# A change to a kernel

A Trainium2 kernel in Tile. Each change is traced through the code before it is run; then its result is given, and at the end why.

## The inputs

From the reference program:

~~~python
D_MODEL = 1024
BATCH = 1
SEQ = 1024
DEPTH = 2
DEC_BATCH = 8
DEC_SEQ = 8
PAST_LEN = 8192
PAGE_SIZE = 128
N_MIXERS = 2
N_S5_LAYERS = (DEPTH + 1) // 2
N_RWKV_LAYERS = DEPTH // 2
S5_GROUP = 16
S5_GROUPS = D_MODEL // S5_GROUP
S5_STATE = 64
RWKV_HEAD = 64
RWKV_HEADS = D_MODEL // RWKV_HEAD
DECAY_LORA = 64
AAA_LORA = 64
MV_LORA = 32
GATE_LORA = 128
RWKV_GN_EPS = 64e-5
MEM_TOKENS = 256
XA_HEADS = 4
XA_HEAD_DIM = D_MODEL // XA_HEADS
D_FF = 4 * D_MODEL
LN_EPS = 1e-5
DEEPNORM_ALPHA = (2.0 * DEPTH) ** 0.25
DEEPNORM_BETA = (8.0 * DEPTH) ** -0.25
kernel_name = "s5_rwkv7_memxattn_deepnorm_step"
~~~

The reference program's inputs, by name, type and shape:

~~~text
x_prompt: float32 [1, 1024, 1024]
x_sample: float32 [8, 8, 1024]
mem_prompt: float32 [1, 256, 1024]
cache_mem_k: float32 [2, 8, 256, 4, 256]
cache_mem_v: float32 [2, 8, 256, 4, 256]
state_s5_re: float32 [1, 8, 64, 64]
state_s5_im: float32 [1, 8, 64, 64]
state_rwkv: float32 [1, 8, 16, 64, 64]
state_shift: float32 [1, 8, 1024]
ln_g: float32 [2, 3, 1024]
ln_b: float32 [2, 3, 1024]
s5_a_re: float32 [1, 64, 64]
s5_a_im: float32 [1, 64, 64]
s5_log_dt: float32 [1, 64]
s5_b_re: float32 [1, 64, 64, 16]
s5_b_im: float32 [1, 64, 64, 16]
s5_c_re: float32 [1, 64, 16, 64]
s5_c_im: float32 [1, 64, 16, 64]
s5_d: float32 [1, 1024]
s5_w_glu_v: float32 [1, 1024, 1024]
s5_w_glu_g: float32 [1, 1024, 1024]
rwkv_mu: float32 [1, 6, 1024]
rwkv_w_r: float32 [1, 1024, 1024]
rwkv_w_k: float32 [1, 1024, 1024]
rwkv_w_v: float32 [1, 1024, 1024]
rwkv_w_o: float32 [1, 1024, 1024]
rwkv_w0: float32 [1, 1024]
rwkv_w1: float32 [1, 1024, 64]
rwkv_w2: float32 [1, 64, 1024]
rwkv_a0: float32 [1, 1024]
rwkv_a1: float32 [1, 1024, 64]
rwkv_a2: float32 [1, 64, 1024]
rwkv_v0: float32 [0, 1024]
rwkv_v1: float32 [0, 1024, 32]
rwkv_v2: float32 [0, 32, 1024]
rwkv_g1: float32 [1, 1024, 128]
rwkv_g2: float32 [1, 128, 1024]
rwkv_k_k: float32 [1, 1024]
rwkv_k_a: float32 [1, 1024]
rwkv_r_k: float32 [1, 16, 64]
rwkv_lnx_g: float32 [1, 1024]
rwkv_lnx_b: float32 [1, 1024]
xa_w_q: float32 [2, 1024, 1024]
xa_w_k: float32 [2, 1024, 1024]
xa_w_v: float32 [2, 1024, 1024]
xa_w_o: float32 [2, 1024, 1024]
mlp_w1: float32 [2, 1024, 4096]
mlp_w2: float32 [2, 4096, 1024]
~~~

## The kernel

This version passes the check below. Parts that the changes do not touch are left out, as marked.

~~~python
import math
from contextlib import ExitStack
import concourse.bass as bass
import concourse.tile as tile
from concourse import mybir
from concourse.masks import make_identity
F32 = mybir.dt.float32
F32R = mybir.dt.float32r
I32 = mybir.dt.int32
AF = mybir.ActivationFunctionType
ALU = mybir.AluOpType
AX = mybir.AxisListType
PSUM = bass.MemoryType.PSUM
# ... lines 14 to 22 left out
class Parts:
    def __init__(s, t):
        s.t, s.o = t, 0
    def tile(s, shape, dtype, name):
        n = math.prod(shape[1:])
        t = s.t[:, s.o:s.o + n]
        s.o += n
        names = "abcd"[:len(shape) - 1]
        return t.rearrange(f"p ({' '.join(names)}) -> p {' '.join(names)}", **dict(zip(names, shape[1:])))
    def seek(s, o):
        s.o = o
class Net:
    def __init__(s, nc, tc, I, O):
        s.nc, s.tc, s.I, s.O = nc, tc, I, O
# ... lines 37 to 39 left out
    def mul(s, e, out, a, b):
        e.tensor_tensor(out=out, in0=a, in1=b, op=ALU.mult)
    def add(s, e, out, a, b):
        e.tensor_tensor(out=out, in0=a, in1=b, op=ALU.add)
    def sub(s, e, out, a, b):
        e.tensor_tensor(out=out, in0=a, in1=b, op=ALU.subtract)
    def mm(s, out, lhsT, rhs, start=True, stop=True, **k):
        s.lastmm = s.t.matmul(out=out, lhsT=lhsT, rhs=rhs, start=start, stop=stop, **k)
    def mm3(s, ps, wh, wl, xh, xl, first, last):
        s.mm(ps, wh, xh, first, False)
        s.mm(ps, wh, xl, False, False)
        s.mm(ps, wl, xh, False, last)
    def split(s, src, hi, lo, elo=None):
        s.a.copy(out=hi, in_=src)
        s.lastlo = (elo or s.v).tensor_tensor(out=lo, in0=src, in1=hi.bitcast(F32), op=ALU.subtract)
    def wtile(s, src, e=None, cols=1024, rows=128):
        raw = s.raw.tile([128, 1024], F32, name="raw")[:rows, :cols]
        s.load = s.d.dma_start(out=raw, in_=src)
        hi, lo = (s.even(s.wp, 1024, n)[:rows, :cols] for n in ("wh", "wl"))
        s.a.copy(out=hi, in_=raw)
        s.lastlo = (e or s.g).tensor_tensor(out=lo, in0=raw, in1=hi.bitcast(F32), op=ALU.subtract)
# ... lines 61 to 86 left out
    def consts(s, pool):
        nc = s.nc
        s.ident = pool.tile([128, 128], F32, name="ident")
        make_identity(nc, s.ident)
# ... lines 91 to 96 left out
    def cmul(s, pool, orr, oi, ar, ai, br, bi, e=None, nm="c"):
# ... lines 98 to 103 left out
        t1 = view(pool.tile([128, 512], F32, name=nm + "m1", tag=nm + "m1"))
        t2 = view(pool.tile([128, 512], F32, name=nm + "m2", tag=nm + "m2"))
        s.mul(e, t1, ar, br)
        s.mul(e, t2, ai, bi)
        t3 = view(pool.tile([128, 512], F32, name=nm + "m3", tag=nm + "m3"))
        t4 = view(pool.tile([128, 512], F32, name=nm + "m4", tag=nm + "m4"))
        s.mul(e, t3, ar, bi)
        s.mul(e, t4, ai, br)
        s.sub(e, orr, t1, t2)
        s.add(e, oi, t3, t4)
    def rnd(s, out, x, scale):
        v = s.v
        v.tensor_scalar(out=out, in0=x, scalar1=scale, scalar2=None, op0=ALU.mult)
        v.tensor_scalar(out=out, in0=out, scalar1=MAGIC, scalar2=None, op0=ALU.add)
        v.tensor_scalar(out=out, in0=out, scalar1=MAGIC, scalar2=None, op0=ALU.subtract)
    def horner(s, out, r, cs, first):
        s.v.tensor_scalar(out=out, in0=r, scalar1=first, scalar2=None, op0=ALU.mult)
        for c in cs:
            s.v.scalar_tensor_tensor(out=out, in0=out, scalar=c, in1=r, op0=ALU.add, op1=ALU.mult)
    def expx(s, P, out, x):
# ... lines 124 to 130 left out
        v.scalar_tensor_tensor(out=r, in0=k, scalar=-0.693359375, in1=x2, op0=ALU.mult, op1=ALU.add)
        v.scalar_tensor_tensor(out=r, in0=k, scalar=2.12194440e-4, in1=r, op0=ALU.mult, op1=ALU.add)
        s.horner(out, r, [1 / 720, 1 / 120, 1 / 24, 1 / 6, 0.5, 1.0], 1 / 5040)
        v.tensor_scalar(out=out, in0=out, scalar1=1.0, scalar2=None, op0=ALU.add)
        v.tensor_scalar(out=k, in0=k, scalar1=127.0, scalar2=8388608.0, op0=ALU.add, op1=ALU.mult)
        v.tensor_copy(out=ki, in_=k)
        s.mul(v, out, out, ki.bitcast(F32))
    def sincos(s, P, sn, cs, x):
# ... lines 139 to 142 left out
        for c in C2PI:
            v.scalar_tensor_tensor(out=r, in0=k, scalar=-c / 4, in1=src, op0=ALU.mult, op1=ALU.add)
# ... lines 145 to 147 left out
        v.scalar_tensor_tensor(out=ps, in0=ps, scalar=1.0, in1=r, op0=ALU.add, op1=ALU.mult)
# ... lines 149 to 151 left out
        v.scalar_tensor_tensor(out=k, in0=q, scalar=-4.0, in1=k, op0=ALU.mult, op1=ALU.add)
        v.scalar_tensor_tensor(out=q, in0=k, scalar=-1.0, in1=k, op0=ALU.mult, op1=ALU.max)
        kc, ks = r, r2
        v.tensor_scalar(out=kc, in0=q, scalar1=-1.0, scalar2=1.0, op0=ALU.mult, op1=ALU.add)
        v.tensor_scalar(out=ks, in0=q, scalar1=-1.0, scalar2=2.0, op0=ALU.mult, op1=ALU.add)
# ... lines 157 to 162 left out
        s.sub(v, cs, k, q)
    def unit(s, P, c, sn):
# ... lines 165 to 169 left out
        v.tensor_scalar(out=q, in0=q, scalar1=-0.5, scalar2=1.5, op0=ALU.mult, op1=ALU.add)
        s.mul(v, c, c, q)
        s.mul(v, sn, sn, q)
    def s5_setup(s, P, sm):
# ... lines 174 to 176 left out
        def T(nm):
            return (P if nm in ("mag8", "fre", "fim") else sm).tile([128, 64], F32, name=nm)
        dt, x1, ang = T("dt"), T("x1"), T("ang")
        s.expx(sm, dt, ldt)
# ... lines 181 to 183 left out
        s.expx(sm, mag, x1)
# ... lines 185 to 188 left out
        s.sincos(sm, un_s, un_c, ang)
        er, ei = sm.tile([128, 9, 64], F32, name="er"), sm.tile([128, 9, 64], F32, name="ei")
# ... lines 191 to 194 left out
        def bc(t, m, n=64):
            return t.unsqueeze(1).to_broadcast([128, m, n])
        def T2(nm):
            return sm.tile([128, 32], F32, name=nm)
        for m in (1, 2, 4):
            s.cmul(sm, er[:, m + 1:2 * m + 1], ei[:, m + 1:2 * m + 1], er[:, 1:m + 1], ei[:, 1:m + 1],
                   bc(er[:, m], m), bc(ei[:, m], m), g, "p")
        den, t1, nre = T("den"), T("t1_"), T("nre")
        s.fre, s.fim = T("fre"), T("fim")
        s.mul(v, den, lre, lre)
        s.mul(g, t1, lim, lim)
        s.add(v, den, den, t1)
        v.reciprocal(out=den, in_=den)
        g.tensor_scalar(out=nre, in0=er[:, 1], scalar1=-1.0, scalar2=0.0, op0=ALU.add, op1=ALU.add)
        s.mul(g, s.fre, nre, lre)
        s.mul(g, t1, ei[:, 1], lim)
        s.add(g, s.fre, s.fre, t1)
        s.mul(g, s.fre, s.fre, den)
        s.mul(g, s.fim, ei[:, 1], lre)
        s.mul(g, t1, nre, lim)
        s.sub(g, s.fim, s.fim, t1)
        s.mul(g, s.fim, s.fim, den)
# ... lines 217 to 222 left out
        a.copy(out=s.e8, in_=er[:, 8])
        a.activation(out=s.i8[0:64], in_=ei[0:64, 8], func=AF.Copy, scale=-1.0)
        a.copy(out=s.i8[64:128], in_=ei[64:128, 8])
# ... lines 226 to 230 left out
                              in_=src[r].rearrange("p (b h i) -> p b h i", h=2, i=2)[:, :, h])
        for i in range(3):
            c2, s2 = T2(f"uc{i}"), T2(f"us{i}")
            s.cmul(sm, c2, s2, uc, us, uc, us)
            uc, us = c2, s2
        s.unit(sm, uc, us)
        s.loC, s.loS = P.tile([128, 16, 32], F32, name="loC"), P.tile([128, 16, 32], F32, name="loS")
        s.hiC, s.hiS = P.tile([128, 8, 32], F32, name="hiC"), P.tile([128, 8, 32], F32, name="hiS")
        for C, S in ((s.loC, s.loS), (s.hiC, s.hiS)):
            v.memset(C[:, 0], 1.0)
            v.memset(S[:, 0], 0.0)
        v.tensor_copy(out=s.loC[:, 1], in_=uc)
        v.tensor_copy(out=s.loS[:, 1], in_=us)
        def doubled(C, S, n):
            m = 1
            while 2 * m < n:
                lo, hi = m + 1, 2 * m + 1
                s.cmul(sm, C[:, lo:hi], S[:, lo:hi], C[:, 1:m + 1], S[:, 1:m + 1], bc(C[:, m], m, 32), bc(S[:, m], m, 32))
                m *= 2
                if 2 * m >= n and hi < n:
                    c = n - hi
                    s.cmul(sm, C[:, hi:n], S[:, hi:n], C[:, 1:c + 1], S[:, 1:c + 1], bc(C[:, m], c, 32), bc(S[:, m], c, 32))
        doubled(s.loC, s.loS, 16)
# ... lines 254 to 293 stand in the diff
            return x_.unsqueeze(2).to_broadcast([128, 4, n, 16])
        CA = s.uca.tile([128, 4, 9, 16], F32, name="CA")
        m2 = tb().rearrange("p (g t c) -> p g t c", g=4, c=16)
        s.mul(g, CA, ch(cr, 9), tab(s.P1, 9))
        s.mul(g, m2, ch(ci, 9), tab(s.P2, 9))
        s.add(g, CA, CA, m2)
        bx = tb()[:, :512].rearrange("p (g t c) -> p g t c", g=4, c=16)
# ... lines 301 to 320 stand in the diff
        kv = Kd.rearrange("(q c) t -> c q t", q=4)
        for j in range(8):
            s.d.dma_start(out=T[(7 - j) * 16:(8 - j) * 16, :, 16 * j:128], in_=kv[0:16, :, 0:128 - 16 * j])
        def hl(tile_, hi):
            r = tile_[:, :, 2 * b:2 * b + 2].rearrange("p n g -> p g n")
            return (r.unsqueeze(3) if hi else r.unsqueeze(2)).to_broadcast([128, 2, 8, 16])
        def t2():
            return tb()[:, :256].rearrange("p (g h l) -> p g h l", g=2, l=16)
        c2, s2, r1, r2 = t2(), t2(), t2(), t2()
        s.mul(v, c2, hl(s.hiC, 1), hl(s.loC, 0))
        s.mul(g, r1, hl(s.hiS, 1), hl(s.loS, 0))
        s.sub(v, c2, c2, r1)
        s.mul(v, s2, hl(s.hiS, 1), hl(s.loC, 0))
        s.mul(g, r2, hl(s.hiC, 1), hl(s.loS, 0))
        s.add(v, s2, s2, r2)
        C2, S2 = (B.tile([128, 4, 128], F32, name=n) for n in ("C2", "S2"))
        for src, dst in ((c2, C2), (s2, S2)):
            src = src.rearrange("p g h l -> p g (h l)")
            for i in range(2):
                for h in range(2):
                    a.activation(out=dst[64 * h:64 * h + 64, 2 * i:2 * i + 2], in_=src[64 * i:64 * i + 64], func=AF.Copy,
                                 scale=-1.0 if h and dst is S2 else 1.0)
        return U, CA, BM, T, C2, S2
    def s5_batch(s, B, b, U, CA, BM, T, C2, S2):
        v, a, g, t = s.v, s.a, s.g, s.t
        g0 = 4 * b
        G = slice(g0, g0 + 4)
        W = B.tile([128, 4, 128], F32, name="W")
        Vs = B.tile([128, 4, 128], F32, name="Vs")
        v.memset(W[:, :, 0:1], 0.0)
        for h in range(2):
            pv = s.pss(272).rearrange("p (g n) -> p g n", g=2)
            for q in range(2):
                s.mm(pv[:, q], BM[:, 2 * h + q], U[:, 2 * h + q])
            hs = slice(2 * h, 2 * h + 2)
            a.copy(out=Vs[0:64, hs, 1:128], in_=pv[64:128, :, 0:127])
            a.copy(out=Vs[64:128, hs, 1:128], in_=pv[0:64, :, 0:127])
            a.copy(out=s.VL[:, g0 + 2 * h:g0 + 2 * h + 2], in_=pv[:, :, 127:136])
            s.mul(v, W[:, hs, 1:128], C2[:, hs, 1:128], pv[:, :, 0:127])
        s.mul(g, Vs[:, :, 1:128], Vs[:, :, 1:128], S2[:, :, 1:128])
        s.add(v, W[:, :, 1:128], W[:, :, 1:128], Vs[:, :, 1:128])
        Gt = B.tile([128, 4, 128], F32, name="Gt")
        for q in range(4):
            v.tensor_tensor_scan(out=Gt[:, q], data0=s.mag8[:, g0 + q:g0 + q + 1].to_broadcast([128, 128]), data1=W[:, q],
                                 initial=0.0, op0=ALU.mult, op1=ALU.add)
        Gs = Vs
        a.copy(out=Gs[0:64], in_=Gt[64:128])
        a.copy(out=Gs[64:128], in_=Gt[0:64])
        H = B.tile([128, 4, 136], F32, name="H")
# ... lines 370 to 376 stand in the diff
        a = s.a
        Ys = B.tile([128, 4, 136], F32, name="Ys")
        for h in range(2):
            py = s.psg(272).rearrange("p (g n) -> p g n", g=2)
            for q in range(2):
                gg = 2 * h + q
                s.mm(py[:, q], CA[:, gg, 1:9].rearrange("p t c -> p (t c)"), H[:, gg], True, False)
                s.mm(py[:, q], T[:, gg], U[:, gg], False, True)
            a.copy(out=Ys[:, 2 * h:2 * h + 2], in_=py)
        Yd = dr.tile([128, 4, 136], F32, name="Yd")
        s.d.dma_start(out=Yd, in_=Ys)
        return Yd
    def s5_gather(s, B, k, yd, X):
        Y = B.tile([128, 8, 136], F32, name="Yg", bufs=1)
        for h in range(2):
            s.d.dma_start(out=Y[64 * h:64 * h + 64], in_=yd[h].rearrange("(j c) g n -> (c g) j n", c=16))
        z = B.tile([128, TT], F32, name="z", bufs=1)
        s.a.activation(out=z.rearrange("p (n j) -> p n j", j=8), in_=Y.rearrange("p j n -> p n j"),
                       func=AF.Gelu_apprx_tanh)
        s.split(z, X[0][:, k], X[1][:, k], (s.g, s.v)[k % 2])
    def s5_final(s, P):
        v, a, g = s.v, s.a, s.g
        hs = P.tile([128, 64, 9], F32, name="hls")
        a.copy(out=hs[0:64], in_=s.HL[64:128])
        a.copy(out=hs[64:128], in_=s.HL[0:64])
        s.mul(v, s.HL, s.HL, s.e8.unsqueeze(2).to_broadcast([128, 64, 9]))
        s.mul(g, hs, hs, s.i8.unsqueeze(2).to_broadcast([128, 64, 9]))
        s.add(v, s.VL, s.VL, s.HL)
        s.add(v, s.VL, s.VL, hs)
        s.d.dma_start(out=s.O["s5"], in_=s.VL)
    def s5(s, x, X, filler):
# ... lines 408 to 413 stand in the diff
                for _ in range(8):
                    next(filler)
                s.s5_setup(P, sm)
            B = es.enter_context(tc.tile_pool(reuse_waits="tile", name="s5b", bufs=2))
            s.uca = es.enter_context(tc.tile_pool(reuse_waits="tile", name="s5u", bufs=4))
            Tt = [P.tile([128, 4, 128], F32, name=f"T{i}") for i in range(4)]
            for i in range(4):
                s.g.memset(Tt[i], 0.0)
            tabs, todo, yd = {0: s.s5_tables(B, 0, Tt, dr), 1: s.s5_tables(B, 1, Tt, dr)}, {}, []
            for b in range(17):
                if b < 16:
                    todo[b] = s.s5_batch(B, b, *tabs.pop(b))
                if b < 14:
                    tabs[b + 2] = s.s5_tables(B, b + 2, Tt, dr)
                if b:
                    yd.append(s.s5_outputs(B, dr, *todo.pop(b - 1)))
                    if b % 2 == 0:
# ... lines 431 to 436 stand in the diff
        s.d.dma_start(out=m, in_=s.I["mem"])
        todo = None
        def turned(kd, p, st):
            pt = s.psg(256)
            for i in range(2):
                s.t.transpose(pt[:, i * 128:i * 128 + 128], st[:, i * 128:i * 128 + 128], s.ident)
            vt = s.tm(256)
            s.a.copy(out=vt, in_=pt)
            s.d.dma_start(out=kd[:, 512:1024].rearrange("p (m d) -> p m d", m=2)[:, :, (p % 2) * 128:(p % 2) * 128 + 128],
                          in_=vt.rearrange("p (m d) -> p m d", m=2))
        for l in range(2):
            for nm, o in (("wk", "mk"), ("wv", "mv")):
                for p in range(8):
                    w = s.raw.tile([128, 1024], F32, name="raw")
                    s.d.dma_start(out=w, in_=s.I[nm][l, p])
                    ps = s.psg(256)
                    for k in range(8):
                        s.mm(ps, w[:, k * 128:k * 128 + 128], m[:, k], k == 0, k == 7)
                    st = s.tm(256)
                    s.a.copy(out=st, in_=ps)
                    s.d.dma_start(out=s.O[o][l, p], in_=st)
                    kd = kvd[l][p // 2]
                    if todo:
                        turned(*todo)
                        todo = None
                    if nm == "wk":
# ... lines 463 to 465 left out
                    if l == 1 and nm == "wv" and p == 7:
                        turned(*todo)
                    yield
    def residual(s, x, p, q, c, ps, first):
        t0, W = c
        xa = x[:, p:p + q, t0:t0 + W]
        if first:
            s.v.scalar_tensor_tensor(out=xa, in0=xa, scalar=ALPHA, in1=ps, op0=ALU.mult, op1=ALU.add)
# ... lines 474 to 481 left out
    def lndirect(s, x, p, c, ps):
        t0, W = c
        for k in ([p - 1] if p else []) + ([p] if p == 7 else []):
            s.mm(ps, s.ones, x[:, k, t0:t0 + W], k == 0, k == 7)
# ... lines 486 to 494 left out
    def lnsteps(s, x, c, li, acc, X=None, new=None, bank=None, done=None):
# ... lines 496 to 498 left out
        def total(t):
            ps = (bank or s.pss)(W)
            s.mm(ps, s.ones, t[:, 0], True, False)
            s.mm(ps, s.ones, t[:, 1], False, True)
            return ps
        direct = isinstance(acc, tuple)
        mean = (acc[0] if direct else total(acc)).unsqueeze(1).to_broadcast([128, 4, W])
        for h in range(2):
            s.sub(v, xc[h], xc[h], mean)
# ... lines 508 to 510 left out
        for h in range(2):
            for q in range(2):
                xq = xc[h][:, 2 * q:2 * q + 2]
                if direct:
# ... lines 515 to 519 left out
                    for i in range(2):
                        s.mm(var, s.ones, t[:, i], h == q == i == 0, h == q == i == 1)
# ... lines 522 to 533 left out
        rb = rs.unsqueeze(1).to_broadcast([128, 4, W])
        for h in range(2):
            s.mul(v, xc[h], xc[h], rb)
            for k in range(4 * h, 4 * h + 4):
                xk, b, w = x[:, k, t0:t0 + W], s.lng[:, li, 1, k:k + 1], s.lng[:, li, 0, k:k + 1]
                if direct and k > 5:
                    v.tensor_scalar(out=xk, in0=xk, scalar1=w, scalar2=b, op0=ALU.mult, op1=ALU.add)
# ... lines 541 to 544 left out
            if X is not None:
                hs = slice(4 * h, 4 * h + 4)
                s.split(xc[h], X[0][:, hs, t0:t0 + W], X[1][:, hs, t0:t0 + W], g if li < 1 else (v, g)[h])
    def rsqrt(s, var, bias, eps, W, n=128, tables=True):
# ... lines 549 to 552 left out
        else:
            s.v.tensor_scalar(out=t, in0=var, scalar1=eps, scalar2=None, op0=ALU.add)
            s.v.tensor_scalar(out=y.bitcast(I32), in0=t.bitcast(I32), scalar1=-0.5, scalar2=1597463007.0,
                              op0=ALU.mult, op1=ALU.add)
        for _ in range(1 if tables else 3):
            s.v.scalar_tensor_tensor(out=t, in0=var, scalar=eps, in1=y, op0=ALU.add, op1=ALU.mult)
            s.v.scalar_tensor_tensor(out=t, in0=t, scalar=-0.5, in1=y, op0=ALU.mult, op1=ALU.mult)
            s.v.scalar_tensor_tensor(out=y, in0=t, scalar=1.5, in1=y, op0=ALU.add, op1=ALU.mult)
# ... lines 561 to 595 left out
    def softmax(s, B, ps, n):
        v, a = s.v, s.a
        mx = B.tile([128, 2], F32, name="mx")[:, :n]
        v.reduce_max(out=mx, in_=ps, axis=AX.X, negate=True)
        v.tensor_scalar(out=mx, in0=mx, scalar1=0.0625, scalar2=None, op0=ALU.mult)
        sm = B.tile([128, 2], F32, name="sm")[:, :n]
        pr = s.tmj(n, 256)
        for i in range(n):
            a.activation(out=pr[:, i], in_=ps[:, i], func=AF.Exp, bias=mx[:, i:i + 1], scale=0.0625,
                         accum_out=sm[:, i:i + 1])
        v.reciprocal(out=sm, in_=sm)
        for i in range(n):
            v.tensor_scalar(out=pr[:, i], in0=pr[:, i], scalar1=sm[:, i:i + 1], scalar2=None, op0=ALU.mult)
        return pr
    def attention(s, l, x, X, kvd, after, B, B1, early, begin):
        tc, v, a, g = s.tc, s.v, s.a, s.g
        s.lnexp()
        with ExitStack() as es:
            Q = es.enter_context(tc.tile_pool(reuse_waits="tile", name="at", bufs=1))
            qs = Q.tile([128, 2, 8, 32], F32, name="qs")
            g.memset(qs, 0.0)
            def query(h, c, wq):
                t0, W = CH[c]
                qh, ql = s.odd(Q, [128, 2, 256], "qhl")
                for dt, q, ps in s.banks(2, W, s.psq):
# ... lines 621 to 623 left out
                    if c == LAST:
                        a.copy(out=qs[:, dt, :, 0:8], in_=ps[:, 0, 256:320].rearrange("p (b t) -> p b t", t=8))
# ... lines 626 to 634 left out
            def probs(ps):
                pr = s.softmax(B, ps, 2)
                ph, pl = (t[:, :, :256] for t in s.odd(B1, [128, 2, 320], "phl"))
                pt = s.pss().rearrange("p (m t) -> p m t", m=2)
                for m in range(2):
                    for i in range(2):
                        s.t.transpose(pt[:, m, i * 128:i * 128 + 128], pr[:, i, m * 128:m * 128 + 128], s.ident)
                s.split(pt, ph, pl)
                return ph, pl
            def values(h, c, kh, kl, ph, pl, os):
# ... lines 645 to 652 left out
                if c == LAST:
                    ps = s.pss().rearrange("p (d f t) -> p d f t", d=2, f=2)
                    for dt in range(2):
                        for hf in range(2):
                            s.t.transpose(ps[:, dt, hf], os[:, hf, dt * 128:dt * 128 + 128], s.ident)
# ... lines 658 to 661 left out
            def load(nm, h, b):
                t = s.raw.tile([128, 1024], F32, name="raw")
                s.d.dma_start(out=t, in_=s.I[nm][l, h, b // 2])
                return t[:, :512], t[:, 512:]
            def sprobs(h):
                ps = s.psq().rearrange("p (f m) -> p f m", f=2)
                for hf in range(2):
                    for b in range(4):
# ... lines 670 to 672 left out
                        for dt in range(2):
                            s.mm(ps[32 * b:32 * b + 32, hf], qs[:, dt, 4 * hf + b], sk[:, dt * 256:dt * 256 + 256],
                                 dt == 0, dt == 1)
                return s.softmax(B, ps, 2)
            def turned(pr):
                pt = s.psq().rearrange("p (f m t) -> p f m t", f=2, m=2)
                for hf in range(2):
                    for m in range(2):
                        s.t.transpose(pt[:, hf, m], pr[:, hf, m * 128:m * 128 + 128], s.ident)
                pT = B1.tile([128, 2, 2, 128], F32, name="pT")
                a.copy(out=pT, in_=pt)
                return pT
            def svalues(h, pT):
                po = s.pss().rearrange("p (f d) -> p f d", f=2)
                for hf in range(2):
                    for b in range(4):
# ... lines 689 to 691 left out
                        for m in range(2):
                            s.mm(po[32 * b:32 * b + 32, hf], pT[:, hf, m, 32 * b:32 * b + 32], sv[:, m * 256:m * 256 + 256],
                                 m == 0, m == 1)
                os = pT.rearrange("p f m t -> p f (m t)")
                a.copy(out=os, in_=po)
# ... lines 697 to 721 left out
            for u, (h, c) in enumerate(units):
# ... lines 723 to 732 left out
                if u + 1 == len(units):
                    es.close()
# ... lines 735 to 755 left out
    def layer(s, l, x, X, kvd, norm1, norm2):
        tc, v, a, g = s.tc, s.v, s.a, s.g
        NB = 16
        with tc.tile_pool(reuse_waits="tile", name="ab", bufs=2) as B, tc.tile_pool(reuse_waits="tile", name="ab1", bufs=1) as B1, ExitStack() as es:
            M = []
            def combined(P):
                (ta, W), (tb, _) = P
                n = 4 * W
                R = [[X[h].rearrange("p k t -> p (k t)")[:, i * n:i * n + n].rearrange("p (k t) -> p k t", t=W)
                      for h in range(2)] for i in range(7)]
                s.split(x[:, 0:4, ta:ta + W], *R[0], g)
                for h in (0, 2):
                    b11, b21, b12, b22 = (x[:, k + h:k + h + 2, t:t + W] for t in (ta, tb) for k in (0, 4))
                    def part(i, t, e):
                        s.split(t, *(r[:, h:h + 2] for r in R[i]), e)
                    t1, t2 = s.lnt(P[0]), s.lnt(P[0])
                    s.sub(v, t1, b12, b11)
                    s.sub(v, t2, b22, t1)
                    part(3, t1, g)
                    part(4, t2, v)
                    t3, t4 = s.lnt(P[0]), s.lnacc(P[0])
                    s.sub(v, t4, b21, t2)
                    s.sub(v, t3, b22, b12)
# ... lines 779 to 781 left out
                s.split(x[:, 4:8, tb:tb + W], *R[2], g)
                return R
            def panels1(i):
                raw = []
                for j in range(2):
                    raw.append(s.raw.tile([128, 1024], F32, name="raw"))
                    s.d.dma_start(out=raw[j], in_=s.I["w1"][l, 2 * i + j])
                T = [[s.even(s.wp, 1024, n) for n in ("wh", "wl")] for _ in range(3)]
                H = [[[t[:, o:o + 512] for t in T[i]] for o in (0, 512)] for i in range(3)]
                spare = [X[h].rearrange("p k t -> p (k t)")[:, 8080:8592] for h in range(2)]
                a11, a12, a21, a22 = (r[:, o:o + 512] for r in raw for o in (0, 512))
                s.split(raw[0], *T[0], g)
# ... lines 794 to 796 left out
                s.sub(v, s3, a11, a21)
                s.sub(v, s2, s1, a11)
                s.sub(v, s4, a12, s2)
                s.split(raw[0], *T[1], g)
                s.split(raw[1], *T[2], g)
                return H[0][0], H[0][1], H[1][1], spare, H[2][1], H[1][0], H[2][0]
# ... lines 803 to 805 left out
            def hidden(W):
                n = hid[0]
                hid[0] += 1
                P, nm, m = ((M[0], "hhl", 288), (M[0], "hhl", 288), (B1, "phl", 320), (B1, "ohl", 320))[n % 4]
                return [t[:, :, :W] for t in s.odd(P, [128, 2, m], nm)]
            def up(P, w, R):
                W = P[0][1]
                a11, a12, s4, a22, s1, s2, s3 = w
                b11, b21, b22, t1, t2, t3, t4 = R
                def product(ps, wt, r, first=True):
                    for k in range(4):
                        c = slice(k * 128, k * 128 + 128)
                        s.mm(ps, wt[0][:, c], r[0][:, k], first and k == 0, False, skip_group_check=True)
                        s.mm(ps, wt[0][:, c], r[1][:, k], False, False, skip_group_check=True)
                        s.mm(ps, wt[1][:, c], r[0][:, k], False, k == 3, skip_group_check=True)
                pa, pb, pc, pd = s.psq(W), s.psq(W), s.pss(W), s.pss(W)
# ... lines 822 to 829 left out
                a.copy(out=U, in_=pa)
                product(pb, s2, t2)
                s.add(v, U, U, pb)
                product(pc, s3, t3)
                s.add(v, V, U, pc)
                product(pd, s1, t1)
                s.add(v, pb, V, pd)
                product(pa, a12, b21, False)
                square(0, 0, pa)
                square(1, 1, pb)
# ... lines 840 to 869 left out
            def begin():
                M.append(es.enter_context(tc.tile_pool(reuse_waits="tile", name="ml", bufs=2)))
# ... lines 872 to 874 left out
            norm = s.attention(l, x, X, kvd, norm1, B, B1, early, begin)
# ... lines 876 to 879 left out
            def step():
                while norms and next(norms[0], norms) is norms:
# ... lines 882 to 889 left out
            for n, (P, i) in enumerate(todo):
                if n:
                    if i == 0:
                        R = combined(P)
# ... lines 894 to 911 left out
    def rwkv_consts(s, P):
# ... lines 913 to 918 left out
        s.v.tensor_scalar(out=s.rv[:, 5], in0=s.rv[:, 3], scalar1=-1.0, scalar2=1.0, op0=ALU.mult, op1=ALU.add)
        s.v.tensor_scalar(out=s.rv[:, 0:2], in0=s.rv[:, 0:2], scalar1=0.5, scalar2=None, op0=ALU.mult)
# ... lines 921 to 923 left out
    def shifted(s, P, c, x):
# ... lines 925 to 928 left out
        for h, e in ((0, g), (1, v)):
# ... lines 930 to 932 left out
            if c == 0:
                s.sub(e, d[:, :, 1:n], x[:, ks, 0:n - 1], xc[:, :, 1:n])
                e.tensor_scalar(out=d[:, :, 0:1], in0=xc[:, :, 0:1], scalar1=-1.0, scalar2=0.0, op0=ALU.mult, op1=ALU.add)
            else:
                s.sub(e, d[:, :, 0:n], x[:, ks, t0 - 1:t0 + n - 1], xc)
            if c == LAST:
                dl = d[:, :, n:].rearrange("p k (b t) -> p k b t", t=8)
                xs = x[:, ks, NP:].rearrange("p k (b t) -> p k b t", t=8)
                s.sub(g, dl[:, :, :, 1:8], xs[:, :, :, 0:7], xs[:, :, :, 1:8])
                s.sub(g, dl[:, :, :, 0], s.sh[:, ks], xs[:, :, :, 0])
            ds.append(d)
        return ds
    def mixed(s, i, c, x, d):
        t0, W = CH[c]
        for k, q, m in s.banks(8, W, s.tm):
            for e in range(q):
                s.v.scalar_tensor_tensor(out=m[:, e], in0=d[(k + e) // 4][:, (k + e) % 4], scalar=s.mu[:, i, k + e:k + e + 1],
                                         in1=x[:, k + e, t0:t0 + W], op0=ALU.mult, op1=ALU.add)
            yield k, q, m
    def mixes(s, c, x, d, lg, D):
        t0, W = CH[c]
        ps = s.psg(W)
        for k, q, m in s.mixed(5, c, x, d):
            for e in range(q):
                s.mm(ps, lg[:, k + e], m[:, e], k + e == 0, k + e == 7)
        t = s.tm(W)
        s.a.activation(out=t, in_=ps, func=AF.Tanh, scale=0.5)
        s.g.tensor_scalar(out=t, in0=t, scalar1=0.5, scalar2=0.5, op0=ALU.mult, op1=ALU.add)
# ... lines 961 to 981 left out
    def solve(s, v, M, Th, tm, n, load, store):
        with s.tc.issue_after(s.ready[0].ins) if v is s.v else ExitStack():
# ... lines 984 to 987 left out
        for j in range(31):
            m = 31 - j
            tmp = tm[:n, :(j + 1) * m].rearrange("p (c i) -> p c i", i=m)
            s.mul(v, tmp, M[:n, j:j + 1, j + 1:32].to_broadcast([n, j + 1, m]),
                  Th[:n, 0:j + 1, j:j + 1].to_broadcast([n, j + 1, m]))
            s.add(v, Th[:n, 0:j + 1, j + 1:32], Th[:n, 0:j + 1, j + 1:32], tmp)
        store(Th, M)
    def rwkv_r(s, x, X, D):
        tc, v, a, g = s.tc, s.v, s.a, s.g
        E = math.exp(-0.5)
        with ExitStack() as es:
            P = es.enter_context(tc.tile_pool(reuse_waits="tile", name="r1", bufs=1))
# ... lines 1000 to 1003 left out
            for i, m in ((0, 1), (1, 4)):
                r = slice(64 * i, 64 * i + 64)
                s.mul(v, lw[:, 1, :, r], lw[:, 0, :, r], s.mu[:, m].unsqueeze(2).to_broadcast([128, 8, 64]))
# ... lines 1007 to 1009 left out
            raw = s.raw.tile([128, 1024], F32, name="raw")
            s.d.dma_start(out=raw, in_=s.I["wa2"])
            s.split(raw, wah, wal, g)
            hid = s.odd(P, [128, TT], "hid")
            def lora(c, d):
                t0, W = CH[c]
                ps = s.psg(W)
                for k in range(8):
                    s.mm(ps, lw[:, 0, k], x[:, k, t0:t0 + W], k == 0, False)
                for k in range(8):
                    s.mm(ps, lw[:, 1, k], d[k // 4][:, k % 4], False, k == 7)
# ... lines 1021 to 1024 left out
            T = es.enter_context(tc.tile_pool(reuse_waits="tile", name="r1u", bufs=2))
            def unit(p, q, c, ps):
# ... lines 1027 to 1031 left out
                for r, dst, vi in ((slice(0, 64), cs, 0), (slice(64, 128), al, 1)):
# ... lines 1033 to 1038 left out
                    g.tensor_scalar(out=dst, in0=dst, scalar1=0.5, scalar2=0.5, op0=ALU.mult, op1=ALU.add)
                for e in range(q):
                    v.tensor_tensor_scan(out=cs[:, e], data0=scm[:, :W], data1=cs[:, e], initial=0.0,
                                         op0=ALU.mult, op1=ALU.add)
# ... lines 1043 to 1046 left out
                a.copy(out=s.PL[:, p:p + q, 4 * c:4 * c + 4], in_=pc[:, :, 0:4, 63])
                if c == LAST:
                    a.copy(out=s.PL[:, p:p + q, 16:24], in_=pc[:, :, 4].rearrange("p e (c t) -> p e c t", t=8)[:, :, :, 7])
# ... lines 1050 to 1052 left out
            with tc.tile_pool(reuse_waits="tile", name="r1d", bufs=1) as Q:
# ... lines 1054 to 1069 left out
    def rwkv_k(s, x, X, D):
        tc, v, a, g = s.tc, s.v, s.a, s.g
        E = math.exp(-0.5)
        with tc.tile_pool(reuse_waits="tile", name="k1d", bufs=1) as Q, tc.tile_pool(reuse_waits="tile", name="k1u", bufs=2) as T:
# ... lines 1074 to 1080 left out
            def t2(n, q, W, **k):
                return T.tile([128, 512], F32, name=n, **k)[:, :q * W].rearrange("p (e t) -> p e t", e=q)
            def load(p, q, c):
                t0, W = CH[c]
                cs, al = t2("cs", q, W), t2("al", q, W) if p < 2 else x[:, p:p + q, t0:t0 + W]
# ... lines 1086 to 1089 left out
            def unit(p, q, c, ps, cs, al):
                t0, W = CH[c]
                pc = t2("pc", q, W)
# ... lines 1093 to 1097 left out
                k2, y = t2("k2", q, W), t2("y", q, W, bufs=3)
# ... lines 1099 to 1105 left out
                s.mm(pn, bo, k2.rearrange("p e t -> p (e t)"))
# ... lines 1107 to 1111 left out
                v.scalar_tensor_tensor(out=y, in0=n2, scalar=-2.0, in1=y, op0=ALU.add, op1=ALU.mult)
                for e in range(q):
                    v.scalar_tensor_tensor(out=pm[:, e, :, 1:], in0=pc_[:, e, :, 1:], scalar=sc(2, e), in1=pc[:, e, :, 0:63],
                                           op0=ALU.mult, op1=ALU.mult)
                    v.tensor_scalar(out=pm[:, e, :, 0], in0=pc_[:, e, :, 0], scalar1=sc(2, e), scalar2=None, op0=ALU.mult)
# ... lines 1117 to 1129 left out
            def removals(p, q, c, pmt, pm, y, kb):
                t0, W = CH[c]
                dg = Dg[0]
# ... lines 1133 to 1210 left out
    def rwkv_vg(s, x, X, D):
        tc, v, a, g = s.tc, s.v, s.a, s.g
        TL = [(t, min(128, TT - t)) for t in range(0, TT, 128)]
        with tc.tile_pool(reuse_waits="tile", name="v1", bufs=1, side="right") as P:
# ... lines 1215 to 1265 left out
    def rwkv_scan(s, x, D):
        tc, v, a, g = s.tc, s.v, s.a, s.g
        L, U_, R1, R2 = slice(0, 64), slice(64, 128), slice(0, 32), slice(32, 64)
        with tc.tile_pool(reuse_waits="tile", name="r2f", bufs=1) as F, tc.tile_pool(reuse_waits="tile", name="r2", bufs=2) as B, \
# ... lines 1270 to 1281 left out
            def prep(ci, bn=None, own=None):
# ... lines 1283 to 1323 left out
                pb = s.psg(16).rearrange("p (h e) -> p h e", h=2)
# ... lines 1325 to 1374 left out
            def outputs(ci, E, Y):
                R = slice(64 * (ci % 2), 64 * (ci % 2) + 64)
# ... lines 1377 to 1384 left out
                return [s.ps.tile([128, 512], F32, name="py", tag="py", bufs=2).rearrange("p (i t) -> p i t", i=8)
                        for _ in range(2)]
            def finish(k, Y, bn, y=None):
                n = 64 if k == 8 else 128
                R = slice(0, n)
# ... lines 1390 to 1414 left out
            def store(k, y, n):
                R = slice(0, n)
# ... lines 1417 to 1423 left out
            def out(c, p0):
# ... lines 1425 to 1429 left out
                for i in range(2):
                    pi = ps[:, i] if c else get()[:, :w]
                    raw = s.raw.tile([128, 1024], F32, name="raw")
# ... lines 1433 to 1530 left out
            smp = sample(sp.enter_context(tc.tile_pool(reuse_waits="tile", name="r2s", bufs=1)), Parts(x.rearrange("p k t -> p (k t)")))
# ... lines 1532 to 1539 left out
            for ci in range(16):
                E = Es.pop(ci)
                if ci == 2:
                    sp.close()
                    W = es.enter_context(tc.tile_pool(reuse_waits="tile", name="r2w", bufs=1))
# ... lines 1545 to 1591 left out
def build(nc, tc, I, O, upto=None):
    n = Net(nc, tc, I, O)
    with ExitStack() as es:
        def pool(*a, **k):
            return es.enter_context(tc.tile_pool(*a, reuse_waits="tile", **k))
# ... lines 1597 to 1599 left out
        n.ps = ps.enter_context(tc.tile_pool(reuse_waits="tile", name="ps1", bufs=1, space=PSUM))
# ... lines 1601 to 1604 left out
        D = {nm: dr.tile([TT, 1024], F32, name="d_" + nm) for nm in ("v", "g")}
        D["kb"] = dr.tile([17, 128, 8, 2, 64], F32, name="d_kb")
        for nm in ("a", "r"):
            D[nm] = dr.tile([17, 128, 8, 64], F32, name="d_" + nm)
# ... lines 1609 to 1619 left out
        if upto != "r_ln":
            with tc.tile_pool(reuse_waits="tile", name="xs", bufs=1, side="right") as xp:
                X = xparts(xp)
                mp = es.enter_context(ExitStack())
                filler = n.memkv(mp.enter_context(tc.tile_pool(reuse_waits="tile", name="mp", bufs=1, side="right")), kvd)
                with tc.tile_pool(reuse_waits="tile", name="raw1", bufs=2) as n.raw:
                    n.s5(x, X, filler)
                with tc.tile_pool(reuse_waits="tile", name="raw2", bufs=3) as n.raw, tc.tile_pool(reuse_waits="tile", name="wp1", bufs=6) as n.wp, tc.tile_pool(reuse_waits="tile", name="ln1", bufs=1) as n.lnp:
                    with tc.tile_pool(reuse_waits="tile", name="ac1", bufs=1) as n.accp:
# ... lines 1629 to 1637 left out
        with tc.tile_pool(reuse_waits="tile", name="raw3", bufs=2) as n.raw, tc.tile_pool(reuse_waits="tile", name="rc", bufs=1) as rc:
# ... lines 1639 to 1644 left out
            with tc.tile_pool(reuse_waits="tile", name="xs2", bufs=1, side="right") as xp:
                X = xparts(xp)
                with tc.tile_pool(reuse_waits="tile", name="wp5", bufs=3) as n.wp:
                    n.rwkv_r(x, X, D)
                with tc.tile_pool(reuse_waits="tile", name="wp9", bufs=5, side="right") as n.wp:
                    n.rwkv_k(x, X, D)
                    n.scan_setup(sc.enter_context(tc.tile_pool(reuse_waits="tile", name="r2p", bufs=1)))
# ... lines 1652 to 1654 left out
            with sc, tc.tile_pool(reuse_waits="tile", name="ps2", bufs=1, space=PSUM) as n.ps:
                n.rwkv_scan(x, D)
        n.ps = pool(name="ps3", bufs=1, space=PSUM)
        with tc.tile_pool(reuse_waits="tile", name="raw4", bufs=3) as n.raw, tc.tile_pool(reuse_waits="tile", name="xs3", bufs=1) as xp, tc.tile_pool(reuse_waits="tile", name="ln3", bufs=1) as n.lnp, \
                tc.tile_pool(reuse_waits="tile", name="wp3", bufs=6) as n.wp:
# ... lines 1660 to 1731 left out
    same = (t[None] // 8) == (t[:, None] // 8)
# ... lines 1733 to 1761 left out
    I = {k: nc.dram_tensor(f"in_{k}_dram", a.shape, mybir.dt.from_np(a.dtype), kind="ExternalInput").ap()
         for k, a in A.items()}
# ... lines 1764 to 1769 left out
~~~

## The check

Each version is built for the chip and then run in the instruction-level simulator with its race detector on. The run must end, and the outputs must be finite and agree with the reference within bounds. A version can fail by a data race, a semaphore race, a deadlock, NaN or inf, wrong values, a read of memory that it has not written, or a refusal by the build. The simulator fills memory that was never written with NaN and refuses most reads of bytes that still belong to an earlier tile. Tile gives a tile its slot at its first write; tiles of one tag take their slots in the order in which the code first writes them, while other ready work may be reordered; a deadlock over slots is found when the kernel is built. The race detector takes semaphore waits and drains, with what follows from them, as order. Queue order serves between TensorE's matmuls and transposes, except in the row-tile case below; on another engine it does not order a compute instruction's write after an earlier compute instruction's read, whatever the distance. It also counts as data races, when nothing orders them, two engines on one PSUM bank and 32-partition quadrant, reads included; two matmuls from different row tiles of one tiling mode into one bank and quadrant; and two Pool instructions in which different Q7 cores both read or both write the same 16 partitions, the cores being counted from each operand's start partition. A wait on an engine's compute instruction covers its earlier compute instructions. Most reads of SBUF or PSUM bytes last written under another tensor's name are refused, padding included.

## Change 1, to the kernel above

~~~diff
--- before.py
+++ after.py
@@ -254,40 +254,39 @@
         s.cmul(sm, s.hiC[:, 1], s.hiS[:, 1], s.loC[:, 8], s.loS[:, 8], s.loC[:, 8], s.loS[:, 8])
         s.unit(sm, s.hiC[:, 1], s.hiS[:, 1])
         doubled(s.hiC, s.hiS, 8)
-        s.h0 = P.tile([128, 64, 8], F32, name="h0")
-        s.d.dma_start(out=s.h0, in_=s.I["h0"])
+        raw = sm.tile([128, 2, 64, 16], F32, name="braw")
+        for b in range(16):
+            s.d.dma_start(out=raw[:, :, 4 * b:4 * b + 4], in_=s.I["s5bc"][b][:, 0:2])
+        t1, t2 = (sm.tile([128, 64, 16], F32, name=n) for n in ("bt1", "bt2"))
+        f_r, f_i = (f.unsqueeze(2).to_broadcast([128, 64, 16]) for f in (s.fre, s.fim))
+        b1, b3 = s.b1[:, 0:64], s.b3[:, 0:64]
+        s.mul(v, b1, f_r, raw[:, 0])
+        s.mul(v, t1, f_i, raw[:, 1])
+        s.sub(v, b1, b1, t1)
+        s.mul(v, b3, f_r, raw[:, 1])
+        s.mul(v, t2, f_i, raw[:, 0])
+        s.add(v, b3, b3, t2)
+        for t in (s.b1, s.b3):
+            v.memset(t[:, 64], 0.0)
         s.VL = P.tile([128, 64, 9], F32, name="VL")
         s.HL = P.tile([128, 64, 9], F32, name="HL")
         s.sd = P.tile([128, 16], F32, name="sd")
         s.d.dma_start(out=s.sd, in_=s.I["s5d"])
         s.dm = P.tile([128, 16], F32, name="dm")
         s.d.dma_start(out=s.dm, in_=s.I["dmask"])
+        s.mul(v, s.dg, s.dm.unsqueeze(1).to_broadcast([128, 16, 16]), s.sd.unsqueeze(2).to_broadcast([128, 16, 16]))
     def s5_tables(s, B, b, Tt, dr):
         v, a, g, t = s.v, s.a, s.g, s.t
         g0 = 4 * b
         G = slice(g0, g0 + 4)
-        bcr = B.tile([128, 4, 4, 16], F32, name="bcr")
-        s.d.dma_start(out=bcr, in_=s.I["s5bc"][b])
+        bcr = B.tile([128, 2, 4, 16], F32, name="bcr")
+        s.d.dma_start(out=bcr, in_=s.I["s5bc"][b][:, 2:4])
         U = s.uca.tile([128, 4, 136], F32, name="U")
         s.d.dma_start(out=U, in_=s.I["u5"][:, G])
-        br, bi, cr, ci = (bcr[:, i] for i in range(4))
+        cr, ci = (bcr[:, i] for i in range(2))
+        b1, b3 = s.b1[:, G], s.b3[:, G]
         def tb():
             return B.tile([128, 576], F32, name="tb", tag="tb", bufs=5)
-        def sm(nm):
-            return B.tile([128, 4, 16], F32, name=nm)
-        f_r = s.fre[:, G].unsqueeze(2).to_broadcast([128, 4, 16])
-        f_i = s.fim[:, G].unsqueeze(2).to_broadcast([128, 4, 16])
-        b1, b2, b3, b4 = sm("b1"), sm("b2"), sm("b3"), sm("b4")
-        s.mul(v, b1, f_r, br)
-        s.mul(v, b2, f_i, bi)
-        s.mul(v, b3, f_r, bi)
-        s.mul(v, b4, f_i, br)
-        s.sub(v, b1, b1, b2)
-        s.add(v, b3, b3, b4)
-        Bst = B.tile([128, 5, 16], F32, name="Bst")
-        v.memset(Bst[:, 4], 0.0)
-        v.tensor_copy(out=Bst[0:64, 0:4], in_=b1[0:64])
-        v.tensor_copy(out=Bst[64:128, 0:4], in_=b3[64:128])
         def tab(tile_, n):
             return tile_[:, 0:n, G].rearrange("p t g -> p g t").unsqueeze(3).to_broadcast([128, 4, n, 16])
         def ch(x_, n):
@@ -301,20 +300,20 @@
         by = tb()[:, :512].rearrange("p (g t c) -> p g t c", g=4, c=16)
         s.mul(v, bx, ch(b1, 8), tab(s.Q1, 8))
         s.mul(v, by, ch(b3, 8), tab(s.Q2, 8))
-        s.add(v, bx, bx, by)
         pb = s.psq()
         for q in range(4):
-            t.transpose(pb[:, q * 128:q * 128 + 128], bx[:, q].rearrange("p t c -> p (t c)"), s.ident)
+            for b_ in (bx, by):
+                s.mm(pb[:, q * 128:q * 128 + 128], b_[:, q].rearrange("p t c -> p (t c)"), s.ident, b_ is bx, b_ is by)
         BM = B.tile([128, 4, 128], F32, name="BM")
         a.copy(out=BM.rearrange("p g m -> p (g m)"), in_=pb)
         pk = s.psq(128)
         for q in range(4):
-            s.mm(pk[32 * q:32 * q + 32], Bst[:, q:q + 2].rearrange("p g c -> p (g c)"),
-                 CA[:, q, 0:8].rearrange("p t c -> p (t c)"))
+            for r, b_ in ((slice(0, 64), s.b1), (slice(64, 128), s.b3)):
+                s.mm(pk[32 * q:32 * q + 32], b_[r, g0 + q:g0 + q + 2].rearrange("p g c -> p (g c)"),
+                     CA[r, q, 0:8].rearrange("p t c -> p (t c)"), b_ is s.b1, b_ is s.b3)
         Ks = B.tile([128, 128], F32, name="Ks")
-        a.copy(out=Ks, in_=pk)
-        v.scalar_tensor_tensor(out=Ks[:, 0:16], in0=s.dm, scalar=s.sd[:, b:b + 1], in1=Ks[:, 0:16],
-                               op0=ALU.mult, op1=ALU.add)
+        a.copy(out=Ks[:, 16:128], in_=pk[:, 16:128])
+        s.add(v, Ks[:, 0:16], s.dg[:, b], pk[:, 0:16])
         Kd = dr.tile([128, 128], F32, name="Kd")
         s.d.dma_start(out=Kd, in_=Ks)
         T = Tt[b % 4]
@@ -370,7 +369,7 @@
         s.mul(v, Gt, Gt, C2)
         s.mul(g, Gs, Gs, S2)
         s.sub(v, H[:, :, 0:128], Gt, Gs)
-        a.copy(out=H[:, :, 128:136], in_=s.h0[:, G])
+        s.d.dma_start(out=H[:, :, 128:136], in_=s.I["h0"][:, G])
         a.copy(out=s.HL[:, G], in_=H[:, :, 127:136])
         return U, CA, T, H
     def s5_outputs(s, B, dr, U, CA, T, H):
@@ -408,6 +407,10 @@
         tc = s.tc
         P = Parts(x.rearrange("p k t -> p (k t)"))
         with tc.tile_pool(reuse_waits="tile", name="s5d", bufs=3, space=DRAM) as dr, ExitStack() as es:
+            C = es.enter_context(tc.tile_pool(reuse_waits="tile", name="s5c", bufs=1))
+            place = P.o
+            s.b1, s.b3 = (p.tile([128, 65, 16], F32, name=n) for p, n in ((P, "b1"), (C, "b3")))
+            s.dg = P.tile([128, 16, 16], F32, name="dg")
             with tc.tile_pool(reuse_waits="tile", name="s5s", bufs=1) as sm:
                 s.prm = sm.tile([128, 4, 64], F32, name="prm")
                 s.d.dma_start(out=s.prm, in_=s.I["s5p"])
@@ -431,6 +434,7 @@
                         s.s5_gather(B, b // 2 - 1, yd[-2:], X)
                 for _ in range(4 if b == 16 else 1):
                     next(filler)
+            P.seek(place)
             s.s5_final(P)
     def memkv(s, mp, kvd):
         m = mp.tile([128, 8, 256], F32, name="mem")
~~~

### Trace

1. The hunks in order.
- Setup: drops SBUF `h0`; adds `braw` [128,2,64,16], `bt1`, `bt2` in pool `sm`; computes `s.b1`, `s.b3` for all 64 groups, zeroes index 64, fills `s.dg`.
- Tables: `bcr` shrinks to [128,2,4,16]; per-batch `b1..b4` and `Bst` go.
- `bx+by` add and four transposes become eight accumulating matmuls into `pb` against `s.ident`.
- `pk` matmul is split into two, over partitions 0:64 and 64:128; `Ks` is filled by a ScalarE copy and a VectorE add, both from `pk`.
- `H[:, :, 128:136]` now comes by DMA from `s.I["h0"]`.
- `s5`: new pool `s5c` holds `b3`; `b1` and `dg` are carved from `x` through `Parts`; `P.seek(place)` precedes `s5_final`.

2. Are the `braw` loads complete before use? `s5bc[b]` is [128,4,4,16], since old `bcr` had that shape. `[:, 0:2]` is [128,2,4,16], matching `raw[:, :, 4*b:4*b+4]`. b=0 fills groups 0:4, b=7 28:32, b=15 60:64; all 64 are written under `braw`. Dim 0 is the partition on the SBUF side. Index 0 is old `br`, index 1 old `bi`; `[:, 2:4]` gives `cr`, `ci`.

3. Do the coefficients match? `b1 = f_r*br - f_i*bi`, `b3 = f_r*bi + f_i*br`, equal to the removed `b1-b2` and `b3+b4`. All operands are SBUF from partition 0 on VectorE. `s.fre`, `s.fim` are written earlier in setup. `s.dg[:, b, c] = dm[:, c]*sd[:, b]` equals the removed `in0=s.dm, scalar=s.sd[:, b:b+1]` product; both DMAs precede it in the code.

4. Space. New in `sm`: `braw` 2·64·16·4 = 8192 B, `bt1` and `bt2` 4096 B each; `s5c` 65·16·4 = 4160 B; 20544 B per partition during setup. In `x`: 1040 + 256 elements added, 512 (`h0`) removed, net 784. `x` has 8·TT elements, with TT = 136·8 = 1088, so 8704. Some of the other allocations stand in lines left out; neither total can be formed.

5. Do the `pb` matmuls equal the transposes? `out = lhsT.T @ rhs` with `rhs = s.ident` gives `bx[:, q].T`, then adds `by[:, q].T`. Flags: `bx` start=True, stop=False; `by` start=False, stop=True. `pb` is 512 fp32, one bank. q=0 writes columns 0:128, q=3 384:512. The Trainium skill, PSUM — Partial Sum Buffer, states that a first matmul clears the written-bits of the bank, not the data. Does q=1's start damage q=0? Group q=0 has ended with its `by` matmul before it, so only bits are lost, and `BM` reads data. All eight use K=128, M=128, one row tile, ordered by the TensorE queue.

6. Do the `pk` values hold? Old `Bst` had `b1` on partitions 0:64 and `b3` on 64:128; the sum over 128 partitions equals the two half sums. Group index `g0+q : g0+q+2`: b=0,q=0 reads 0:2; b=7,q=3 reads 31:33; b=15,q=3 reads 63:65, index 64 being the memset. For q=3, b<15, the second group is now real data where `Bst[:, 4]` was zero. It lands in `pk` partitions 112:128. `kv[0:16]` takes c in 0:16 of each 32-row block, so rows 16:32 are unused; they are finite. The arithmetic is unchanged.

7. Are the two `pk` matmuls ordered? Run q=0, b=0:
- first: `lhsT = s.b1[0:64, 0:2]` (K=64, M=32), `rhs = CA[0:64, 0, 0:8]`, out `pk[0:32]`, columns 0:128, start=True.
- second: `lhsT = s.b3[64:128, 0:2]`, `rhs = CA[64:128, 0, 0:8]`, out `pk[0:32]`, same columns, start=False.
The Trainium skill, TensorE: Matmul & The Clock Gate, states that the row tile follows the operands' start partition and that matmuls in distinct row groups run concurrently. The first sits at row 0, the second at row 64; both are 64×32, one tiling mode. Both write the same bank and quadrant 0, the same bytes. q=1, 2, 3 repeat this in quadrants 1, 2, 3, for every b.

8. Does anything separate them? The loop `for r, b_ in ((slice(0, 64), s.b1), (slice(64, 128), s.b3)):` issues them back to back on TensorE, with no drain, critical section or manual dependency. Tile gives two TensorE instructions queue order only, and the check does not accept queue order across row tiles of one tiling mode. A wait of the second matmul on `s.b3` is on VectorE's setup work, which does not follow the first matmul. The PSUM page also states that different row tiles of one tiling mode writing one bank and quadrant raise a collision error at 4 or more fp32 columns per matmul. The old form was one K=128 matmul per quadrant, so no such pair existed. The check lists this pair as a data race, first met in `s5_tables(B, 0, ...)` at q=0.

9. The two readers of `pk`. `a.copy(out=Ks[:, 16:128], in_=pk[:, 16:128])` and `s.add(v, Ks[:, 0:16], s.dg[:, b], pk[:, 0:16])` put ScalarE and VectorE on one bank, all four quadrants. Before, VectorE read only `Ks`. Tile serializes same-bank pairs of two engines within one tensor, and both read `pk`, so an order is expected. The add has one PSUM input, which is legal. Were the order missing, this too would be a data race, later than step 8.

10. The `H` DMA. Destination [128,4,8] from `h0[:, G]` [128,4,8], 32-byte runs, fp32 both sides, no cast. Columns 128:136 are disjoint from VectorE's 0:128. `a.copy(out=s.HL[:, G], in_=H[:, :, 127:136])` reads both writers' bytes after them in the code, and Tile tracks both on tile `H`.

11. The seek. `place` is taken before `b1`; `hls` takes 64·9 = 576 elements there, inside `b1`'s 1040. `VL`, `HL`, `e8`, `i8` are carved after `dg`, beyond offset `place`+1296, and are untouched. The last read of `b1` is in `s5_tables` for b=15; the `hls` writes come later on the same tile `x`, and Tile draws the write-after-read edges to those reads of `b1` whose bytes they overwrite.

12. Removed blocks. The `bx+by` add carried the VectorE-to-TensorE edge; the matmuls now read `bx` and `by` directly and wait on each. `by` stays live until TensorE reads it. Tag `tb` has 5 slots and seven tiles per call: `m2`, `bx`, `by`, `c2`, `s2`, `r1`, `r2`. First writes run `c2`, `r1`, `s2`, `r2`; the sixth and seventh can take slots that `m2`, `bx`, `by` release after the `CA` add and the `pb` matmuls, none of which depends on `s2` or `r2`. No cycle forms there.

13. Weighing. Values, indices, the seek and slots close. A refusal for space or for an accumulation group spanning row tiles is possible at build, but the printed lines do not show it, and the Trainium skill does not say that such a group is refused. The pair in steps 7 and 8 is present on every schedule and is reached in the first `s5_tables` call. The forecast is a data race in PSUM on `pk`.

Verdict before the run: it fails with a data race (chance of passing: 9 in 100).

### Result

The version failed with a data race.

~~~text
PsumBankConflict: PSUM bank conflict (core 0): PE WRITE(pq_607) and the earlier PE WRITE(pq_607) both use PSUM bank 4, partitions 0-31, and nothing orders them: the earlier instruction is PE instruction #75 and engine PE is only synchronized with PE instructions through #56. PSUM collision: two Tensor Engine matmuls from different row tiles (stationary operands at SBUF partitions 0 and 64, tiling mode 64x32) write the same PSUM bank quadrant (partitions 0-31 and 0-31) without ordering. The PE array runs different row tiles of one tiling mode concurrently; on trn2 this is NRT error 1004 (PSUM_COLLISION) at 4 or more fp32 columns per matmul and silently wrong sums at 1-2 columns.
Prior Instruction I-608 :  PE Matmult wait:S[Pool_49]>=38 out=[dt.float32@pq_607_set:[[512, 32], [1, 128]]] in=[dt.float32@CA_587_set:[[576, 64], [1, 128]], dt.float32@x_77_set:[[8704, 64], [1, 32]]] start_tensor_calc=True stop_tensor_calc=False tile_size=(64, 32) tile_position=(0, 0) 
Current Instruction I-609 :  PE Matmult out=[dt.float32@pq_607_set:[[512, 32], [1, 128]]] in=[dt.float32@CA_587_set+36864:[[576, 64], [1, 128]], dt.float32@b3_116_set+66560:[[1040, 64], [1, 32]]] start_tensor_calc=False stop_tensor_calc=True tile_size=(64, 32) tile_position=(64, 0) 
~~~

## Trying a fix

Steps 7 and 8 found it: I-608 and I-609, tile_position (0, 0) and (64, 0), both write pq_607, bank 4, partitions 0-31. A repair needs one 128-row matmul per quadrant; `Ks`, idle until `pk` is read, can hold the stacked coefficients without new space.

~~~diff
--- before.py
+++ after.py
@@ -307,10 +307,10 @@
         BM = B.tile([128, 4, 128], F32, name="BM")
         a.copy(out=BM.rearrange("p g m -> p (g m)"), in_=pb)
+        Ks = B.tile([128, 128], F32, name="Ks")
+        for r, b_ in ((slice(0, 64), s.b1), (slice(64, 128), s.b3)):
+            v.tensor_copy(out=Ks[r, 0:80], in_=b_[r, g0:g0 + 5].rearrange("p g c -> p (g c)"))
         pk = s.psq(128)
         for q in range(4):
-            for r, b_ in ((slice(0, 64), s.b1), (slice(64, 128), s.b3)):
-                s.mm(pk[32 * q:32 * q + 32], b_[r, g0 + q:g0 + q + 2].rearrange("p g c -> p (g c)"),
-                     CA[r, q, 0:8].rearrange("p t c -> p (t c)"), b_ is s.b1, b_ is s.b3)
-        Ks = B.tile([128, 128], F32, name="Ks")
+            s.mm(pk[32 * q:32 * q + 32], Ks[:, 16 * q:16 * q + 32], CA[:, q, 0:8].rearrange("p t c -> p (t c)"))
         a.copy(out=Ks[:, 16:128], in_=pk[:, 16:128])
         s.add(v, Ks[:, 0:16], s.dg[:, b], pk[:, 0:16])
~~~

Each quadrant now gets one matmul over 128 rows, so no two row tiles meet. The slices reach column 16·3+32 = 80, all written. `Ks` is overwritten only after the matmuls that read it, an order Tile draws. No space is added. `Ks` takes its slot earlier, but its predecessor's `Kd` store does not depend on it. The likelier risk is a fault hidden behind the first, in the `H` DMA or the seek. Chance of passing: 86 in 100.

The patched version passed the check.

The run confirms that one 128-row matmul per quadrant closes the fault. The patched version was not run on a chip. This cures it: the second row tile is gone. It gives up the direct read of `s.b1` and `s.b3` for `pk`: two VectorE copies per call return, as does the stacking that the change had removed. A stacked tile of its own in `B` would be another place, at a cost in space. A single 128-row matmul is not the only repair, as the try has it: a semaphore wait between the two matmuls, or a PSUM tile for each row tile with the halves added afterwards, would also keep them apart.

## Why change 1 failed

Queue order does not separate TensorE writes from different row tiles of one tiling mode into one bank and quadrant; the message states this, and the Trainium skill, PSUM — Partial Sum Buffer, leaves that synchronization to software. Before the change, `Bst` stacked both halves, so each quadrant took a single matmul over all the rows.

A chip would be harmed too (not run): by the message and the page, these matmuls are wide enough to raise the collision error.

The trace in hindsight. Steps 7 and 8 decided it, and they hold.

The results settle the doubts of steps 4 and 13: the build refused neither the space nor an accumulation group spanning row tiles. The patched version keeps the ScalarE and VectorE reads of `pk` and passed, which settles step 9 for the check.

Step 11 placed `e8` and `i8` after `dg` although their allocation is left out. Step 5 took the bank layout of `s.psq` from an unprinted definition.

To carry over. When matmuls over different partition ranges write one PSUM bank and quadrant, whether to the same bytes or to disjoint columns, check each operand's start partition: in one tiling mode, different starts are different row tiles, and TensorE queue order alone does not separate their writes.
